# A change to a kernel

A Trainium2 kernel in Tile. Each change is traced through the code before it is run; then its result is given, and at the end why.

## The inputs

From the reference program:

~~~python
D_MODEL = 1024
BATCH = 1
SEQ = 256
DEPTH = 2
HEAD_DIM = 64
N_MIXERS = 4
GROUP_WIDTH = D_MODEL // N_MIXERS
N_GROUP_HEADS = GROUP_WIDTH // HEAD_DIM
DIFF_HALF = HEAD_DIM // 2
ROPE_THETA = 10000.0
MAX_POS_OFFSET = 4096
Q_BLOCK = 128
MOBA_BLOCK = 256
MOBA_TOPK = 3
MOBA_Q_BLOCK = 32
NSA_CMP_LEN = 32
NSA_CMP_STRIDE = 16
NSA_CMP_HIDDEN = 256
NSA_SEL_BLOCK = 64
NSA_SEL_TOPK = 16
NSA_WINDOW = 512
NSA_N_BRANCH = 3
D_FF = 3584
N_EXPERTS = 8
TOP_K = 2
MOE_ROW_BLOCK = 256
PLE_DIM = 256
LN_EPS = 1e-5
RMS_EPS = 1e-5
DEEPNORM_ALPHA = (2 * DEPTH) ** 0.25
DEEPNORM_BETA = (8 * DEPTH) ** -0.25
IN_SPLITS = (GROUP_WIDTH,) * 10 + (HEAD_DIM,) * 6 + (N_GROUP_HEADS * NSA_N_BRANCH,)
N_IN = sum(IN_SPLITS)
kernel_name = 'hymba_style_sb_diff_moba_nsa_deepnorm_moe'
_drawn_inputs = setup_inputs
def setup_inputs(seed: int = 0) -> dict:
    key = jax.random.key(seed)
    ks = jax.random.split(key, 24)
    f32 = jnp.float32
    n_dense = (DEPTH + 1) // 2
    n_moe = DEPTH // 2
    def nrm(k, shape, scale):
        return jax.random.normal(k, shape, f32) * scale
    offsets = jax.random.randint(ks[2], (BATCH, 1), 0, MAX_POS_OFFSET, dtype=jnp.int32)
    return {
        'x': nrm(ks[0], (BATCH, SEQ, D_MODEL), 1.0),
        'p': nrm(ks[1], (DEPTH, BATCH, SEQ, PLE_DIM), 1.0),
        'positions': offsets + jnp.arange(SEQ, dtype=jnp.int32)[None, :],
        'w_in': nrm(ks[3], (DEPTH, D_MODEL, N_IN), D_MODEL ** -0.5),
        'w_out': nrm(ks[4], (DEPTH, D_MODEL, D_MODEL), D_MODEL ** -0.5 * DEEPNORM_BETA),
        'ln_mix_g': 1.0 + nrm(ks[5], (DEPTH, D_MODEL), 0.02),
        'ln_mix_b': nrm(ks[6], (DEPTH, D_MODEL), 0.02),
        'diff_lambda': nrm(ks[7], (DEPTH, 4, DIFF_HALF), 0.1),
        'diff_gain': 1.0 + nrm(ks[8], (DEPTH, HEAD_DIM), 0.02),
        'nsa_cmp_pos': nrm(ks[9], (DEPTH, 2, NSA_CMP_LEN, HEAD_DIM), 0.1),
        'nsa_cmp_w1': nrm(ks[10], (DEPTH, 2, NSA_CMP_LEN * HEAD_DIM, NSA_CMP_HIDDEN), (NSA_CMP_LEN * HEAD_DIM) ** -0.5),
        'nsa_cmp_w2': nrm(ks[11], (DEPTH, 2, NSA_CMP_HIDDEN, HEAD_DIM), NSA_CMP_HIDDEN ** -0.5),
        'ffn_w1': nrm(ks[12], (n_dense, D_MODEL, D_FF), D_MODEL ** -0.5),
        'ffn_w3': nrm(ks[13], (n_dense, D_MODEL, D_FF), D_MODEL ** -0.5),
        'ffn_w2': nrm(ks[14], (n_dense, D_FF, D_MODEL), D_FF ** -0.5 * DEEPNORM_BETA),
        'moe_router': nrm(ks[15], (n_moe, D_MODEL, N_EXPERTS), D_MODEL ** -0.5),
        'moe_w1': nrm(ks[16], (n_moe, N_EXPERTS, D_MODEL, D_FF), D_MODEL ** -0.5),
        'moe_w3': nrm(ks[17], (n_moe, N_EXPERTS, D_MODEL, D_FF), D_MODEL ** -0.5),
        'moe_w2': nrm(ks[18], (n_moe, N_EXPERTS, D_FF, D_MODEL), D_FF ** -0.5 * DEEPNORM_BETA),
        'ln_ffn_g': 1.0 + nrm(ks[19], (DEPTH, D_MODEL), 0.02),
        'ln_ffn_b': nrm(ks[20], (DEPTH, D_MODEL), 0.02),
        'ple_proj': nrm(ks[21], (DEPTH, PLE_DIM, D_MODEL), PLE_DIM ** -0.5),
        'ple_gate': nrm(ks[22], (DEPTH, D_MODEL, D_MODEL), D_MODEL ** -0.5),
    }
def setup_inputs(seed=0):
    import zlib
    import numpy as np
    out = dict(_drawn_inputs(seed))
    spreads = {}
    factors = {'diff_lambda': 3.629, 'diff_gain': 8.0, 'nsa_cmp_pos': 8.0}
    for name, (base, spread) in spreads.items():
        noise = np.random.default_rng([zlib.crc32(name.encode()), seed]).standard_normal(out[name].shape)
        drawn = base * np.exp(spread * noise) if base else spread * noise
        out[name] = __import__('jax').numpy.asarray(drawn.astype(out[name].dtype))
    for name, factor in factors.items():
        out[name] = (out[name] * factor).astype(out[name].dtype)
    return out
~~~

## The kernel

This version passes the check below. Parts that the changes do not touch are left out, as marked.

~~~python
import math
from contextlib import ExitStack
import numpy as np
import concourse.bass as bass
import concourse.tile as tile
from concourse import mybir
FT = mybir.dt.float32
FR = mybir.dt.float32r
BF = mybir.dt.bfloat16
I32 = mybir.dt.int32
U32 = mybir.dt.uint32
AF = mybir.ActivationFunctionType
OP = mybir.AluOpType
AX = mybir.AxisListType
S, D, DEPTH = 256, 1024, 2
NT = S // 128
KD = D // 128
N_IN = 2956
D_FF, N_EXP = 3584, 8
# ... lines 20 to 36 left out
SPLIT_BUFS = 5
UNIT = 1024
CHUNK = 2048
def build(tc, I, out):
    nc = tc.nc
    ctx = ExitStack()
    with ctx:
        body(ctx, tc, nc, I, out)
def body(ctx, tc, nc, I, out):
    consts = ctx.enter_context(tc.tile_pool(name="consts", bufs=1))
    pers = ctx.enter_context(tc.tile_pool(name="pers", bufs=1))
    wpool = ctx.enter_context(tc.tile_pool(name="wpool", bufs=1))
    psum = ctx.enter_context(tc.tile_pool(name="psum", bufs=1, space=bass.MemoryType.PSUM))
    def ps_tile(shape, tag, bufs):
        return psum.tile(shape, FT, tag=tag, name=tag, bufs=bufs)
# ... lines 52 to 55 left out
    rings = {"raw": (wpool, RAW_BUFS)}
    turn = [0]
    side = [None]
    def chunk(ring="raw", pool=None, bufs=None):
        if pool is None:
            pool, bufs = rings[ring]
        return pool.tile([128, CHUNK], FT, tag=ring, name=ring, bufs=bufs)
    def load_raw(src, shape):
        names = [n for j in range(4) for n, (_, bufs) in rings.items() if j < bufs]
        turn[0] += 1
        t = chunk(names[turn[0] % len(names)])
        n = int(np.prod(shape[1:]))
        v = t[:, :n].rearrange("p (a b) -> p a b", a=shape[1])
        if src is not None:
            nc.sync.dma_start(v, src)
        return v
    last = {}
    ahead = []
    def split_unit(v, space=None, engine=nc.vector):
        sh = [128] + list(v.shape[1:])
        n = int(np.prod(sh[1:]))
        if space is None:
            hi = wpool.tile([128, UNIT], FR, tag="whi", name="whi", bufs=SPLIT_BUFS)
            lo = wpool.tile([128, UNIT], FR, tag="wlo", name="wlo", bufs=SPLIT_BUFS)
        else:
            hi, lo = (x.bitcast(FR) for x in halves(space()))
        hi = hi[:, :n].rearrange("p (a b) -> p a b", a=sh[1])
        lo = lo[:, :n].rearrange("p (a b) -> p a b", a=sh[1])
        nc.scalar.activation(hi, v, AF.Copy)
        with ExitStack() as order:
            if ahead:
                ahead[0] -= 1
                if ahead[0] < 0:
                    order.enter_context(tc.issue_after(ahead[1].ins))
                if ahead[0] < -4:
# ... lines 91 to 104 stand in the diff
                    yield wh[:, j], wl[:, j]
    def weights_down(wd, c):
        for a in range(2):
            r0 = c * 512 + a * 256
            yield from weights(wd[r0:r0 + 256].rearrange("(p j) n -> p j n", j=2), [128, 2, D])
    def split_sb(hi, lo, src):
        ins = nc.scalar.activation(hi, src, AF.Copy)
        last["lo"] = nc.vector.tensor_sub(lo, src, hi.bitcast(FT))
        return ins
    def mm3(ps, xh, xl, wh, wl, first, last):
        nc.tensor.matmul(ps, xh, wh, start=first, stop=False)
        nc.tensor.matmul(ps, xl, wh, start=False, stop=False)
        return nc.tensor.matmul(ps, xh, wl, start=False, stop=last)
    def distance(rel):
        nc.gpsimd.iota(rel, pattern=[[1, 128]], base=0, channel_multiplier=-1)
        return rel
    rel = distance(chunk()[:, :128].bitcast(I32))
    ident = consts.tile([128, 128], FT, name="ident")
    nc.vector.tensor_scalar(ident, rel, 0.0, None, op0=OP.is_equal)
    h = pers.tile([128, NT, D], FT, name="h")
    def load_x(t):
        nc.sync.dma_start(h[:, t], I["x"][0, t * 128:(t + 1) * 128])
# ... lines 127 to 132 left out
    before = consts.tile([128, 128], BF, name="before")
    ones_b = consts.tile([128, 128], BF, name="ones_b")
    mask_c = consts.tile([128, NT, 4, NCMP], BF, name="mask_c")
    slots = consts.tile([128, 256], FT, name="slots")
# ... lines 137 to 147 left out
    def fill_constants(words):
        left = [0]
        def scratch(shape, dt):
            n = int(np.prod(shape[1:]))
            v = words[:shape[0], left[0]:left[0] + n].bitcast(dt)
            left[0] += n
            if len(shape) == 2:
                return v
            names = "abcd"[:len(shape) - 1]
            return v.rearrange(f"p ({' '.join(names)}) -> p {' '.join(names)}",
                               **{c: m for c, m in zip(names, shape[1:])})
# ... lines 159 to 164 left out
        nc.vector.tensor_scalar(before, rel, 0.0, None, op0=OP.is_gt)
        nc.vector.memset(ones_b, 1.0)
        ciot = scratch([128, NT, 4, NCMP], I32)
        nc.gpsimd.iota(ciot, pattern=[[-128, NT], [0, 4], [16, NCMP]], base=31, channel_multiplier=-1)
        nc.vector.tensor_scalar(mask_c, ciot, 0.0, NEG, op0=OP.is_gt, op1=OP.mult)
        nc.gpsimd.iota(slots, pattern=[[1, 256]], base=1, channel_multiplier=0,
# ... lines 171 to 179 left out
        nc.sync.dma_start(pos_i, I["positions"].rearrange("o (t p) -> p (o t)", p=128))
# ... lines 181 to 183 left out
        nc.sync.dma_start(invf, I["inv_freq"].to_broadcast([128, 48]))
# ... lines 185 to 199 left out
        for cs, sn, a, b in ((cosB, sinB, 0, 16), (cosC, sinC, 16, 48)):
            n = b - a
            for j in range(2):
                nc.scalar.activation(cs[:, :, j], absr[:, :, a:b], AF.Sin, bias=halfpi, scale=-1.0)
                ins = nc.scalar.activation(sn[:, :, j], ang[:, :, a:b], AF.Sin, scale=2.0 * j - 1.0)
        table("natural_log_exp_and_others", ins)
        nc.vector.memset(epsc, EPS)
        posenc = scratch([64, 128], FT)
        nc.sync.dma_start(posenc, I["nsa_cmp_pos"].rearrange("i c (l2 two) d -> (i c l2) (two d)", two=2))
# ... lines 209 to 212 left out
        nc.sync.dma_start(dl.rearrange("p i a b -> p (i a b)"),
                          I["diff_lambda"].rearrange("i a b -> (i a b)").unsqueeze(0).to_broadcast([128, 256]))
        dg = scratch([128, DEPTH, 64], FT)
        nc.sync.dma_start(dg.rearrange("p i a -> p (i a)"),
                          I["diff_gain"].rearrange("i a -> (i a)").unsqueeze(0).to_broadcast([128, 128]))
# ... lines 218 to 223 left out
        for i in range(DEPTH):
            li = 0.8 - 0.6 * math.exp(-0.3 * i)
            nc.vector.tensor_scalar(neglam[:, i:i + 1], neglam[:, i:i + 1], -li, None, op0=OP.add)
            nc.vector.tensor_scalar(gains[:, i], dg[:, i], 1.0 - li, None, op0=OP.mult)
    def turn_tile(src, n, hi, lo, t, k0=0):
        ts = slice(t * 128, (t + 1) * 128)
        for k in range(k0, n, 4):
            m = min(4, n - k)
            p = work().rearrange("p (a b) -> p a b", a=4)[:, :m]
            for j in range(m):
                nc.tensor.transpose(p[:, j], src[:, t, (k + j) * 128:(k + j + 1) * 128], ident)
            ins = split_sb(hi[:, k:k + m, ts], lo[:, k:k + m, ts], p)
        return ins
    def turned(n, tag, pool):
        return [pool.tile([128, n, S], FR, name=tag + c, tag=tag + c) for c in "hl"]
    def x_split(src, n, tag, pool=pers):
        hi, lo = turned(n, tag, pool)
# ... lines 241 to 251 stand in the diff
        for t in range(NT):
            if t and between is not None:
                between()
            ts = slice(t * 128, (t + 1) * 128)
            with ExitStack() as order:
                if after is not None:
                    order.enter_context(tc.issue_after(last[after].ins))
                for k, (wh, wl) in enumerate(parts):
                    if second is not None and (t, k) == (0, K // 2):
                        with tc.issue_after(ins.ins):
                            second[1]()
                    for f, p in enumerate(ps[t]):
                        fs = slice(f * 512, f * 512 + p.shape[1])
                        ins = mm3(p, xT[0][:, k, ts], xT[1][:, k, ts], wh[:, fs], wl[:, fs],
                                  k == 0, k == K - 1)
            last["linear"] = ins
    def ple_turn(i, pt, ph, pl):
# ... lines 269 to 276 stand in the diff
            ts = slice(t * 128, (t + 1) * 128)
            for k, (wh, wl) in enumerate(parts):
                for f in range(2):
                    fs = slice(f * 512, (f + 1) * 512)
                    mm3(ps[t][f], ph[:, k, ts], pl[:, k, ts], wh[:, fs], wl[:, fs], k == 0, k == 1)
        def bring():
            for t in range(NT):
                for f in range(2):
                    nc.scalar.activation(pp[:, t, f * 512:(f + 1) * 512], ps[t][f], AF.Copy)
        return bring
    def load_row(name, i, dst):
        nc.sync.dma_start(dst, I[name][i].unsqueeze(0).to_broadcast([128, D]))
        return dst
    def load_gb(name, i, rows):
        return [load_row(f"ln_{name}_{c}", i, r) for c, r in zip("gb", rows)]
    def halves(words):
        return words[:, :D], words[:, D:]
    def rsqrt(y, x, pool):
        n = x.shape[1]
# ... lines 296 to 299 left out
        for _ in range(3):
# ... lines 301 to 303 left out
    def table(name, after=None):
        if after is None:
            return tc.keep_in_program_order(nc.scalar.preload_act_table_set(name))
        with tc.issue_after(after.ins):
            return nc.scalar.preload_act_table_set(name)
    class Norm:
        def __init__(self, t, gb, ps, sm, z, sq):
            self.t, self.gb, self.z, self.sm = t, gb, z[t], sm[:, t]
            if ps is not None:
                for f in range(2):
                    fs = slice(f * 512, (f + 1) * 512)
                    nc.vector.scalar_tensor_tensor(h[:, t, fs], h[:, t, fs], ALPHA, ps[f], op0=OP.mult,
                                                   op1=OP.add, accum_out=self.sm[:, f:f + 1])
            self.nm = pers.tile([128, 1], FT, name="lnnm", tag="lnnm", bufs=2)
            nc.vector.tensor_scalar(self.nm, self.sm[:, 0:1], self.sm[:, 1:2], -1.0 / D, op0=OP.add, op1=OP.mult)
            self.ss = pers.tile([128, 1], FT, name="lnss", tag="lnss", bufs=2)
            nc.scalar.activation(sq, h[:, t], AF.Square, bias=self.nm, accum_out=self.ss)
        def scale(self):
            zi = nc.vector.scalar_tensor_tensor(self.z, h[:, self.t], self.nm, self.gb[0], op0=OP.add, op1=OP.mult)
            last["sqrt"] = nc.scalar.activation(self.ss, self.ss, AF.Sqrt, bias=epsc, scale=1.0 / D)
            self.rs = pers.tile([128, 1], FT, name="lnrs", tag="lnrs", bufs=2)
            nc.vector.reciprocal(self.rs, self.ss)
            return zi
        def finish(self):
            for f in range(2):
                fs = slice(f * 512, (f + 1) * 512)
                nc.vector.scalar_tensor_tensor(h[:, self.t, fs], self.z[:, fs], self.rs, self.gb[1][:, fs],
                                               op0=OP.mult, op1=OP.add)
# ... lines 332 to 341 stand in the diff
        if each is not None:
            each(0, hT)
        ps = produce and produce(1)
        if produce is not None:
            bring = meanwhile and meanwhile()
        with tc.issue_after(zi.ins):
            n1 = Norm(1, gb, ps, sm, z, sq())
        n1.scale()
        if bring is not None:
            with tc.issue_after(last["sqrt"].ins):
                bring()
        n1.finish()
        last["turn"] = turn_tile(h, KD, *hT, 1)
        if each is not None:
# ... lines 356 to 366 stand in the diff
                nc.vector.tensor_mul(sg, sg, pp[:, t, fs])
                nc.vector.tensor_add(h[:, t, fs], h[:, t, fs], sg)
                each(t, f)
    class Router:
        def __init__(self, pool):
            rw = pool.tile([128, KD, N_EXP], FT, name="rw")
            nc.sync.dma_start(rw, I["moe_router"][0].rearrange("(k p) e -> p k e", p=128))
            self.w = pool.tile([128, KD, 2, N_EXP], FR, name="rws")
            split_sb(self.w[:, :, 0], self.w[:, :, 1], rw)
            self.ps = []
        def __call__(self, t, hT):
            ts = slice(t * 128, (t + 1) * 128)
            ps = acc()[:2 * N_EXP, :128]
            for k in range(KD):
                w = self.w[:, k].rearrange("p j e -> p (j e)")
                nc.tensor.matmul(ps, w, hT[0][:, k, ts], start=k == 0, stop=False)
                nc.tensor.matmul(ps, w, hT[1][:, k, ts], start=False, stop=k == KD - 1)
            self.ps.append(ps)
    def mixer(i, hT, second=None):
        if i:
            table("natural_log_exp_and_others", last["sigmoid"])
        with tc.tile_pool(name=f"low{i}", bufs=1, reuse_waits="tile") as lp:
            with tc.tile_pool(name=f"attn{i}", bufs=1, reuse_waits="tile") as ap:
                return mixer_body(i, hT, ap, lp, second)
    def mixer_body(i, hT, ap, lp, second):
        hh, hl = hT
        win = I["w_in"][i].rearrange("(k p) n -> p k n", p=128)
        def project(c0, c1, second=None, head=(), between=None, after=None):
            n = c1 - c0
            ps = [acc() for _ in range(NT)]
            linear([[p[:, :n]] for p in ps], hT, win[:, :, c0:c1], [128, KD, n], second=second, head=head, between=between, after=after)
            pj = ap.tile([128, NT, 512], FT, name="pj", tag="pj", bufs=4)
            for t in range(NT):
                nc.scalar.activation(pj[:, t, :n], ps[t][:, :n], AF.Copy)
            return pj
        def rope(dst, src, cs, sn, H, hd):
            half = hd // 2
            sh = [128, NT, H, hd]
            for t in range(NT):
# ... lines 406 to 408 left out
                nc.vector.tensor_mul(dst[:, t], src[:, t], c)
                for j in range(2):
                    s = sn[:, t, j].unsqueeze(1).to_broadcast([128, H, half])
                    nc.vector.tensor_mul(tv[:, :, j * half:(j + 1) * half],
                                         src[:, t, :, (1 - j) * half:(2 - j) * half], s)
# ... lines 414 to 416 left out
        def qk_transpose(q, k, scale):
            qT = ap.tile([128, 2, S], FT, name="qT", tag="qT", bufs=2)
            kT = lp.tile([128, 2, S], FT, name="kT", tag="kT", bufs=2)
            for t in range(NT):
# ... lines 421 to 425 left out
                nc.scalar.activation(qT[:, :, ts], p[:, 0:2], AF.Copy, scale=scale)
                nc.vector.tensor_copy(kT[:, :, ts], p[:, 2:4])
            return qT, kT
        def half(j):
            return slice(64 * j, 64 * j + 64)
        def scores(qT, kT, rows, weigh=()):
# ... lines 432 to 435 left out
            s0 = [work()[:, :256].rearrange("p (a b) -> p a b", a=2) for _ in range(2)]
# ... lines 437 to 443 left out
            s1 = [work().rearrange("p (a b) -> p a b", a=2) for _ in range(2)]
# ... lines 445 to 452 left out
            for t, (ss, P) in enumerate(((s0, P0), (s1, P1))):
# ... lines 454 to 460 left out
                if weigh is not None:
                    for x in weigh:
                        nc.vector.tensor_mul(den[:, t], den[:, t], x[:, t])
                    nc.vector.tensor_mul(P, P, den[:, t].unsqueeze(2).to_broadcast(list(P.shape)))
            return P0, P1, den
        def p_transpose(P0, P1):
# ... lines 467 to 469 left out
            for n, (src, off, dst) in enumerate(((P0, 0, PT0[:, :, :128]), (P1, 0, PT0[:, :, 128:]),
                                                 (P1, 128, PT1))):
                p = work().rearrange("p (a b) -> p a b", a=4)
                for a in range(4):
                    nc.tensor.transpose(p[:, a], src[:, a, off:off + 128], ident)
                if n % 2:
                    nc.vector.tensor_copy(dst, p)
                else:
                    nc.scalar.activation(dst, p, AF.Copy)
# ... lines 479 to 487 left out
        def pv_turned(o, w0, w1, v):
            for b in range(2):
                for j in range(2):
                    a = 2 * b + j
                    nc.tensor.matmul(o[half(j), b], v(0, a), w0(a), start=b == 0, stop=False, skip_group_check=True)
                for j in range(2):
                    a = 2 * b + j
                    nc.tensor.matmul(o[half(j), b, 128:], v(1, a), w1(a), start=False, stop=True,
# ... lines 496 to 501 left out
        def finish(g, o):
            mh[g] = ap.tile([128, 2, S], FR, name="mh", tag="mh", bufs=4)
            ml[g] = ap.tile([128, 2, S], FR, name="ml", tag="ml", bufs=4)
            if len(o.shape) == 3:
# ... lines 506 to 511 left out
        rings.pop("side", None)
        if side[0] is not None:
# ... lines 514 to 518 left out
        G = [dp.tile([128, 16, 32], FT, name="G", tag="G", bufs=2) for _ in range(2)]
# ... lines 520 to 525 left out
        with tc.issue_after(turned_0.ins):
            pjk = project(2560, 2956, second)
        cw2 = dp.tile([128, 2, 2, 2, 64], FT, name="cw2", tag="cw2")
        for j in range(2):
            nc.sync.dma_start(cw2[:, :, :, j].rearrange("p c a d -> p (c a) d"),
                              I["nsa_cmp_w2"][i].rearrange("c (a p) d -> p (c a) d", p=128))
# ... lines 532 to 539 left out
        for j, c0 in enumerate((128, 256)):
# ... lines 541 to 553 left out
        for c in range(2):
            src = bass.AP(tensor=cmpT[c].tensor, offset=cmpT[c].offset,
                          ap=[list(cmpT[c].ap[0]), [2, 16], [16, NCMP]])
            nc.vector.tensor_add(G[c][:, :, :NCMP], src, posT[:, i, c].unsqueeze(2).to_broadcast([128, 16, NCMP]))
# ... lines 558 to 565 left out
        nc.scalar.activation(dqT, p.rearrange("p a t b -> p a (t b)"), AF.Copy, scale=0.125)
        qTD, kTD = qk_transpose(qr.rearrange("p t a d -> p t (a d)"), kk.rearrange("p t a d -> p t (a d)"), 0.125)
        oD = turned_block(acc())
        def branch(br):
            return scores(qTD, kTD[:, br:br + 1].to_broadcast([128, 2, S]), half, [gat[:, :, :, 1 + br]])
        def values(br, got):
            vc0 = (192, 320)[br]
            PT0, PT1 = p_transpose(*got[:2])
            for j in range(2):
                nc.tensor.matmul(oD[half(j)], pjk[:, 0, vc0:vc0 + 64], PT0[:, j::2], start=br == 0, stop=False,
                                 skip_group_check=True)
            for j in range(2):
                nc.tensor.matmul(oD[half(j), :, 128:], pjk[:, 1, vc0:vc0 + 64], PT1[:, j::2], start=False,
                                 stop=False, skip_group_check=True)
        got = branch(0)
        parts_c = list(weights(win[:, :, 1536:2048], [128, KD, 512]))
        hid = work()[:, :2 * 2 * NCMP].rearrange("p (c a n) -> p c a n", c=2, a=2)
        for c in range(2):
            hp = work()[:, :256]
            src = I["nsa_cmp_w1"][i, c].rearrange("(l p) n -> p l n", p=128)
            for l in range(16):
                if l % 8 == 0:
                    raw = load_raw(src[:, l:l + 8], [128, 8, 256])
                rs = slice(32 * (l % 4), 32 * (l % 4) + 32)
                nc.tensor.matmul(hp[rs], G[c][:, l], raw[:, l % 8], start=l < 4, stop=l >= 12,
                                 skip_group_check=True)
            hsb = dp.tile([128, 256], FT, name="hsb", tag="cmpT", bufs=2)
            nc.scalar.activation(hsb, hp, AF.Copy)
# ... lines 594 to 614 left out
        def meanwhile():
            nonlocal got
            with tc.issue_after(last["linear"].ins):
                values(0, got)
            got = branch(1)
        pj = project(1536, 2048, head=parts_c, between=meanwhile, after="scores")
        with tc.issue_after(last["linear"].ins):
# ... lines 622 to 649 left out
        for j in range(2):
            nc.tensor.matmul(oD[half(j)], vcmp, pcT[:, j::2], start=False, stop=True, skip_group_check=True)
# ... lines 652 to 654 left out
        aside = side[0].enter_context(tc.tile_pool(name=f"side{i}", bufs=1, side="right", reuse_waits="tile"))
# ... lines 656 to 659 left out
        P0, P1, den = scores(qT, kT, half)
# ... lines 661 to 675 left out
        for a in range(4):
            for t, (x, y) in enumerate(((A0, B0), (A1, B1))):
# ... lines 678 to 695 left out
        zs = [turned_block(work()) for _ in range(2)]
        for b in range(2):
            for j in range(2):
                nc.tensor.matmul(zs[j][:, b], kT[half(j), b, :128], qT[half(j), b], start=b == 0, stop=False,
# ... lines 700 to 703 left out
        z1 = [turned_block(work()[:, :256]) for _ in range(2)]
        for b in range(2):
            for j in range(2):
                nc.tensor.matmul(z1[j][:, b], kT[half(j), b, 128:], qT[half(j), b, 128:], start=b == 0, stop=False,
# ... lines 708 to 735 left out
        if i % 2 == 0:
            pT = [ap.tile([128, PLE // 128, S], FR, name="pT", tag="qT", bufs=2) for _ in range(2)]
            ple_turn(i, ap.tile([128, NT, PLE], FT, name="pt", tag="mo", bufs=1), *pT)
        wo = I["w_out"][i].rearrange("(k p) n -> p k n", p=128)
        ps = [[acc() for _ in range(2)] for _ in range(NT)]
# ... lines 741 to 755 left out
        else:
            rings["side"] = (aside, SIDE_RAW - 1)
            pp = aside.tile([128, NT, D], FT, name="pp")
        gb = load_gb("mix", i, [row([128, D], FT, "gb") for _ in range(2)])
        parts = {g: list(weights(wo[:, 2 * g:2 * g + 2], [128, 2, D])) for g in (1, 0)}
        def produce(t):
# ... lines 762 to 770 left out
        nT = turned(KD, "hT", pers)
# ... lines 772 to 775 left out
    def swiglu_dense(hT, late, nT, pool, w1d, w3d, w2d):
        hh, hl = hT
        with tc.tile_pool(name="ffn", bufs=1, reuse_waits="tile") as fp:
            y = [[acc() for _ in range(2)] for _ in range(NT)]
            def up(wd, c, between=None):
                ps = [work() for _ in range(NT)]
                linear([[p] for p in ps], hT,
                       wd.rearrange("(k p) n -> p k n", p=128)[:, :, c * 512:(c + 1) * 512],
                       [128, KD, 512], between=between)
                return ps
            def turn(sl):
                gh = fp.tile([128, 4, S], FR, name="gh", tag="gh", bufs=2)
                gl = fp.tile([128, 4, S], FR, name="gl", tag="gl", bufs=2)
# ... lines 789 to 795 left out
            def down(gT, c):
                parts = list(weights_down(w2d, c))
                def tile(t):
                    ts = slice(t * 128, (t + 1) * 128)
                    for j, (wh, wl) in enumerate(parts):
                        for f in range(2):
                            fs = slice(f * 512, (f + 1) * 512)
                            mm3(y[t][f], gT[0][:, j, ts], gT[1][:, j, ts], wh[:, fs], wl[:, fs],
# ... lines 804 to 807 left out
            def turn_last():
                nonlocal gT
                if sl is not None:
                    gT = turn(sl)
            for c in range(NFC + 1):
                if c == NFC - 1:
                    gb = late()
# ... lines 815 to 831 left out
            norm_turn(nT, tile, gb, None, halves(chunk("post")),
                      lambda: pool.tile([128, D], BF, name="lnsq", tag="sg", bufs=1))
    def swiglu_moe(hT, logits, closing):
        hh, hl = hT
        with tc.tile_pool(name="moe", bufs=1, reuse_waits="tile") as mp:
            hsh = mp.tile([128, NT, D], FR, name="hsh")
            hsl = mp.tile([128, NT, D], FR, name="hsl")
# ... lines 839 to 841 left out
            lgT = mp.tile([128, D], FT, name="lgT", tag="xs", bufs=1)[:2 * N_EXP, :S]
# ... lines 843 to 868 left out
            slot = mp.tile([128, NT, N_EXP], FT, name="slot")
# ... lines 870 to 874 left out
            with tc.issue_after(last["turn"].ins):
                for t in range(NT):
                    done["hs"] = split_sb(hsh[:, t], hsl[:, t], h[:, t])
            xg_h = pers.tile([128, KD, 256], FR, name="xgh", tag="hTh")
            xg_l = pers.tile([128, KD, 256], FR, name="xgl", tag="hTl")
            gate = mp.tile([128, NT, N_EXP], FT, name="gate")
# ... lines 881 to 883 left out
            over = mp.tile([128, 1], I32, name="over")
            expert = [0]
            def gates():
# ... lines 887 to 893 left out
                nc.vector.tensor_add(gate, ohe[:, :, 0], ohe[:, :, 1])
            def ranks():
# ... lines 896 to 909 left out
                for src, dst in ((slot, slot_r), (gate, gate_r)):
                    for t in range(NT):
                        tmp = words[:, 64:128].rearrange("p (a b) -> p a b", a=8)
                        nc.vector.tensor_mul(tmp, perm, src[:, t, None, :].to_broadcast([128, 8, N_EXP]))
# ... lines 914 to 918 left out
                for r, n in enumerate(PLACES):
# ... lines 920 to 923 left out
                nc.vector.tensor_scalar(over, most, 128.0, None, op0=OP.is_gt)
                for r in range(1, N_EXP):
                    expert.append(nc.values_load(ids[0:1, r:r + 1], engines=(mybir.EngineType.SP,),
                                                 min_val=0, max_val=N_EXP - 1))
            def of_expert(name, r):
                if r == 0:
                    return I[name][0, 0]
                return I[name][0, bass.ds(expert[r], 1)].rearrange("e k n -> (e k) n")
            def gather(r, n, off, half):
                small = n < 128
                sr, gr = (slot, gate) if r == 0 else (slot_r, gate_r)
                oh = mp.tile([128, NT, 128], FR, name="oh", tag="oh", bufs=1)
# ... lines 936 to 940 left out
                if off == 0 and r == 0:
                    with tc.issue_after(done["oh"].ins):
                        gates()
                        ranks()
                xs = mp.tile([128, D], FT, name="xs", tag="xs", bufs=1)
                for f in range(2):
# ... lines 947 to 951 left out
                    nc.scalar.activation(xs[:, fs], p, AF.Copy)
                if small:
                    x = mp.tile([128, KD, 64], FT, name="xe", tag="xe", bufs=1)[:, :, :n]
                    p = work()[:, :KD * n].rearrange("p (a b) -> p a b", b=n)
                    for k in range(KD):
                        nc.tensor.transpose(p[:, k], xs[:n, k * 128:(k + 1) * 128], ident[:n, :n])
                    nc.scalar.activation(x, p, AF.Copy)
                else:
                    b0 = half * 128
                    x = xg_h[:, :, b0:b0 + 128], xg_l[:, :, b0:b0 + 128]
                    for k0 in range(0, KD, 4):
# ... lines 963 to 965 left out
                        ins = split_sb(x[0][:, k0:k0 + 4], x[1][:, k0:k0 + 4], p)
                    if off == 0 and r == 0:
                        table("silu_and_others", ins)
                p = work()
                ohT = mp.tile([128, NT, 128], FR, name="ohT", tag="ohT", bufs=3)
# ... lines 971 to 975 left out
                nc.scalar.activation(ohT, p[:, :256].rearrange("p (t b) -> p t b", t=NT), AF.Copy)
# ... lines 977 to 979 left out
            class Big:
# ... lines 981 to 986 left out
                def up(self, name, c, between=None):
                    c0, n = self.cols[c]
                    ps = [work() for _ in self.banks(c)]
                    src = of_expert(name, self.r).rearrange("(k p) n -> p k n", p=128)[:, :, c0:c0 + n]
                    for k, (wh, wl) in enumerate(weights(src, [128, KD, n])):
                        if between is not None and k == 4:
                            between()
                        for f, p in enumerate(ps):
                            fs = slice(f * 512, (f + 1) * 512)
                            mm3(p, self.x[0][:, k], self.x[1][:, k], wh[:, fs], wl[:, fs], k == 0, k == KD - 1)
                    return ps
                def turn(self, g, c):
                    gh = mp.tile([128, 8, 128], FR, name="gh", tag="gh")
                    gl = mp.tile([128, 8, 128], FR, name="gl", tag="gl")
# ... lines 1001 to 1007 left out
                def down(self, gT, c):
                    if self.y is None:
                        self.y = [acc() for _ in range(2)]
                    c0, n = self.cols[c]
                    for b in range(n // 512):
                        for j, (wh, wl) in enumerate(weights_down(of_expert("moe_w2", self.r), c0 // 512 + b)):
                            for f in range(2):
                                fs = slice(f * 512, (f + 1) * 512)
                                mm3(self.y[f], gT[0][:, 4 * b + j], gT[1][:, 4 * b + j], wh[:, fs], wl[:, fs],
                                    (c, b, j) == (0, 0, 0), (c, 4 * b + j) == (len(self.cols) - 1, n // 128 - 1))
                def y_split(self, w, ys):
                    yh = mp.tile([128, D], FR, name="yh", tag="gh")
                    yl = mp.tile([128, D], FR, name="yl", tag="gl")
                    for f, y in enumerate(ys):
# ... lines 1022 to 1033 left out
            class Small(Big):
# ... lines 1035 to 1043 left out
                def up(self, name, c, between=None):
                    c0, n = self.cols[c]
                    ps = [work()[:, :w] for w in self.banks(c)]
                    src = of_expert(name, self.r).rearrange("(k p) n -> p k n", p=128)[:, :, c0:c0 + n]
                    for k in range(KD):
                        raw = load_raw(src[:, k:k + 1], [128, 1, n])
                        if between is not None and k == 4:
                            between()
                        for f, p in enumerate(ps):
                            for u in range(self.q):
                                o = u * (n // self.q) + f * 512
                                nc.tensor.matmul(p[self.rows(u)], self.x[:, k], raw[:, 0, o:o + p.shape[1]],
                                                 start=k == 0, stop=k == KD - 1, skip_group_check=True)
                    return ps
                def turn(self, g, c):
                    w = self.cols[c][1] // self.q
                    gT = mp.tile([128, 8, 128], FT, name="ge", tag="gh")
                    for j0 in range(0, w // 128, 4):
                        m = min(4, w // 128 - j0)
                        p = work().rearrange("p (a b) -> p a b", a=4)[:, :m]
                        for j in range(m):
                            o = 128 * j0 + 256 * (j // 2)
                            src = g[:, o + j % 2:o + 256:2] if o + 256 <= w else g[:, o:o + 128]
                            nc.tensor.transpose(p[:, j], src, ident)
                        nc.scalar.activation(gT[:, j0:j0 + m], p, AF.Copy)
                    return gT
                def down(self, gT, c):
                    if self.y is None:
                        self.y = acc()[:, :D // self.q]
# ... lines 1073 to 1076 left out
                    for u in range(self.q):
                        for a in range(w // 256):
                            r0 = c0 + u * w + a * 256
                            raw = load_raw(wd[r0:r0 + 256].rearrange("(p j) n -> p j n", j=2), [128, 2, D])
                            parts += [(raw[:, j], 2 * a + j, u) for j in range(2)]
                            self.multiply(gT, c, parts)
                        if w % 256 and u % 2:
                            raw = load_raw(None, [128, 2, D])
                            for j in range(2):
                                r0 = c0 + (u + j) * w - 128
                                nc.sync.dma_start(raw[:, j], wd[r0:r0 + 128])
                            parts += [(raw[:, j], w // 128 - 1, u - 1 + j) for j in range(2)]
                            self.multiply(gT, c, parts)
                def multiply(self, gT, c, parts):
                    w = D // self.q
                    for raw, j, u in parts:
                        self.left = getattr(self, "left", D_FF // 128) - 1
                        for f in range(self.q):
                            nc.tensor.matmul(self.y[self.rows(f)], gT[:, j, self.rows(u)],
                                             raw[:, f * w:(f + 1) * w], start=self.left == D_FF // 128 - 1,
                                             stop=self.left == 0, skip_group_check=True)
                    parts.clear()
                def put_back(self):
                    w = D // self.q
# ... lines 1101 to 1116 left out
            def experts(base):
                with ExitStack() as order:
                    experts_in(base, order)
            def experts_in(base, order):
                places = [128] * N_EXP if base else PLACES
                seq = STEPS if base == 0 else [(r, c) for r in range(N_EXP) for c in range(len(Big.cols))]
                first = {}
                for s, (r, c) in enumerate(seq):
# ... lines 1125 to 1127 left out
                def make(r):
                    n = places[r]
                    got = gather(r, n, PLACES[r] if base else 0, halves_[0])
# ... lines 1131 to 1137 left out
                        if f and max(f - 2, 0) == s and r not in made:
                            make(r)
                make(seq[0][0])
                if base == 0:
                    order.enter_context(tc.issue_after(done["oh"].ins))
                    order.enter_context(tc.issue_after(done["hs"].ins))
                if base == 0:
                    for t in range(NT):
                        nc.vector.tensor_scalar(h[:, t], h[:, t], ALPHA, None, op0=OP.mult)
                before_ = g = gT = None
                def turn_last():
                    nonlocal gT
                    if g is not None:
                        gT = before_[0].turn(g, before_[1])
                def finish_last():
                    ex, c = before_
                    if c == len(ex.cols) - 1:
# ... lines 1155 to 1160 stand in the diff
                        nc.scalar.activation(sl[:, f * 512:f * 512 + p.shape[1]], p, AF.Silu)
                    if before_ is not None:
                        before_[0].down(gT, before_[1])
                    elif s == 0:
                        make_for(s)
                    ps = now.up("moe_w3", c)
                    for f, p in enumerate(ps):
                        fs = slice(f * 512, f * 512 + p.shape[1])
                        nc.vector.scalar_tensor_tensor(sl[:, fs], sl[:, fs], now.gs, p, op0=OP.mult, op1=OP.mult)
                    if before_ is not None:
                        make_for(s)
                        finish_last()
                    g, before_ = sl, (now, c)
                    if s == 0 and base == 0:
                        turn_last()
                        now.down(gT, c)
# ... lines 1177 to 1189 stand in the diff
    table("natural_log_exp_and_others")
    turned_0 = turn_tile(h, KD, *hT, 0)
    second = (lambda: load_x(1), lambda: turn_tile(h, KD, *hT, 1))
    for i in range(DEPTH):
        hT, got = mixer(i, hT, None if i else second)
        with tc.tile_pool(name=f"post{i}", bufs=1, reuse_waits="tile") as pool:
            rings["post"] = (pool, POST_RAW)
            if i % 2 == 0:
                nT = turned(KD, "hG", pool)
                table("silu_and_others", last["sqrt"])
                pp = got
                swiglu_dense(hT, lambda: load_gb("ffn", i, halves(chunk("post"))), nT, pool, I["ffn_w1"][i // 2],
                             I["ffn_w3"][i // 2], I["ffn_w2"][i // 2])
            else:
                rings["early"] = (pool, EARLY_RAW)
                own = [(n,) + rings[n] for n in ("early", "post", "side") for _ in range(2)]
# ... lines 1206 to 1211 stand in the diff
                    n = PLE // 128 * S
                    words = held()
# ... lines 1214 to 1238 stand in the diff
                    hT = turned(KD, "hT", pers)
                    each = lambda t, f: turn_tile(h, 4 * f + 4, *hT, t, 4 * f)
                else:
                    each = lambda t, f: nc.sync.dma_start(
                        out[0, t * 128:(t + 1) * 128, f * 512:(f + 1) * 512], h[:, t, f * 512:(f + 1) * 512])
                ple(i, gT, pp, pool, each, kept["gate"] if i % 2 else ())
            rings.pop("post", None)
    side[0].close()
_INS = ["x", "p", "positions", "w_in", "w_out", "ln_mix_g", "ln_mix_b", "diff_lambda", "diff_gain",
        "nsa_cmp_pos", "nsa_cmp_w1", "nsa_cmp_w2", "ffn_w1", "ffn_w3", "ffn_w2", "moe_router",
        "moe_w1", "moe_w3", "moe_w2", "ln_ffn_g", "ln_ffn_b", "ple_proj", "ple_gate"]
def kernel(**inputs):
    import concourse.bacc as _bacc
    from concourse.bass_utils import run_bass_kernel_spmd as _run
    nc = _bacc.Bacc("TRN2", target_bir_lowering=False, num_devices=1)
    arrays = {name: np.ascontiguousarray(inputs[name]) for name in _INS}
    arrays["inv_freq"] = np.concatenate(
        [10000.0 ** (-np.arange(n) / n) for n in (16, 32)]).astype(np.float32)[None]
    feeds, aps = {}, {}
    for name, a in arrays.items():
        feeds[f"in_{name}_dram"] = a
        aps[name] = nc.dram_tensor(f"in_{name}_dram", a.shape, mybir.dt.from_np(a.dtype),
                                   kind="ExternalInput").ap()
    out = nc.dram_tensor("out_0_dram", (1, S, D), FT, kind="ExternalOutput").ap()
# ... lines 1263 to 1266 left out
~~~

## The check

Each version is built for the chip and then run in the instruction-level simulator with its race detector on. The run must end, and the outputs must be finite and agree with the reference within bounds. A version can fail by a data race, a semaphore race, a deadlock, NaN or inf, wrong values, a read of memory that it has not written, or a refusal by the build. The simulator fills memory that was never written with NaN and refuses most reads of bytes that still belong to an earlier tile. Tile gives a tile its slot at its first write; tiles of one tag take their slots in the order in which the code first writes them, while other ready work may be reordered; a deadlock over slots is found when the kernel is built. The race detector takes semaphore waits and drains, with what follows from them, as order. Queue order serves between TensorE's matmuls and transposes, except in the row-tile case below; on another engine it does not order a compute instruction's write after an earlier compute instruction's read, whatever the distance. It also counts as data races, when nothing orders them, two engines on one PSUM bank and 32-partition quadrant, reads included; two matmuls from different row tiles of one tiling mode into one bank and quadrant; and two Pool instructions in which different Q7 cores both read or both write the same 16 partitions, the cores being counted from each operand's start partition. A wait on an engine's compute instruction covers its earlier compute instructions. Most reads of SBUF or PSUM bytes last written under another tensor's name are refused, padding included.

## Change 1, to the kernel above

~~~diff
--- before.py
+++ after.py
@@ -91,14 +91,15 @@
                     ahead.clear()
             engine.tensor_sub(lo, v, hi.bitcast(FT))
         return hi, lo
-    def words_of(src, shape):
+    def words_of(src, shape, brought=()):
         m = UNIT // shape[2]
         r = min(m * (CHUNK // (m * shape[2])), shape[1])
+        brought = list(brought)
         for c in range(0, shape[1], r):
-            yield load_raw(src[:, c:c + r], [128, r, shape[2]])
-    def weights(src, shape, space=None):
+            yield brought.pop(0) if brought else load_raw(src[:, c:c + r], [128, r, shape[2]])
+    def weights(src, shape, space=None, brought=()):
         m = UNIT // shape[2]
-        for raw in words_of(src, shape):
+        for raw in words_of(src, shape, brought):
             for u in range(0, raw.shape[1], m):
                 wh, wl = split_unit(raw[:, u:u + m], space)
                 for j in range(m):
@@ -241,11 +242,11 @@
         for t in range(NT):
             turn_tile(src, n, hi, lo, t)
         return hi, lo
-    def linear(ps, xT, src, shape, between=None, second=None, head=(), after=None):
+    def linear(ps, xT, src, shape, between=None, second=None, head=(), after=None, brought=()):
         K = shape[1]
         parts = list(head)
         n = len(parts)
-        for part in weights(src[:, n:], [128, K - n, shape[2]]) if n < K else ():
+        for part in weights(src[:, n:], [128, K - n, shape[2]], brought=brought) if n < K else ():
             parts.append(part)
             if second is not None and len(parts) == K // 2:
                 second[0]()
@@ -269,8 +270,10 @@
         nc.sync.dma_start(pt, I["p"][i, 0].rearrange("(t p) d -> p t d", p=128))
         for t in range(NT):
             turn_tile(pt, PLE // 128, ph, pl, t)
+    def proj_rows(i):
+        return I["ple_proj"][i].rearrange("(k p) n -> p k n", p=128)
     def ple_weights(i, space=None):
-        return list(weights(I["ple_proj"][i].rearrange("(k p) n -> p k n", p=128), [128, 2, D], space))
+        return list(weights(proj_rows(i), [128, 2, D], space))
     def ple_project(parts, ph, pl, pp):
         ps = [[acc() for _ in range(2)] for _ in range(NT)]
         for t in range(NT):
@@ -332,10 +335,11 @@
     def norm_turn(hT, produce, gb, sm, z, sq, each=None, meanwhile=None):
         if sm is None:
             sm = pers.tile([128, NT, 2], FT, name="lnsm", tag="lnsm", bufs=2)
-        if produce is None:
-            bring = meanwhile()
         n0 = Norm(0, gb, produce and produce(0), sm, z, sq())
         zi = n0.scale()
+        if produce is None:
+            with tc.issue_after(zi.ins):
+                bring = meanwhile()
         n0.finish()
         turn_tile(h, KD, *hT, 0)
         ahead[:] = [AHEAD, last["lo"]]
@@ -356,11 +360,12 @@
             each(1, hT)
     def gate_weights(i, f):
         return I["ple_gate"][i].rearrange("(k p) n -> p k n", p=128)[:, :, f * 512:(f + 1) * 512]
-    def ple(i, hT, pp, pool, each, head=()):
+    def ple(i, hT, pp, pool, each, brought=()):
         for f in range(2):
             fs = slice(f * 512, (f + 1) * 512)
             ps = [acc() for _ in range(NT)]
-            linear([[p] for p in ps], hT, gate_weights(i, f), [128, KD, 512], head=() if f else head)
+            linear([[p] for p in ps], hT, gate_weights(i, f), [128, KD, 512],
+                   brought=brought[2 * f:2 * f + 2])
             for t in range(NT):
                 sg = pool.tile([128, 512], FT, name="sg", tag="sg", bufs=1)
                 last["sigmoid"] = nc.scalar.activation(sg, ps[t], AF.Sigmoid)
@@ -1155,6 +1160,8 @@
                         ex.put_back()
                 for s, (r, c) in enumerate(seq):
                     now = made[r]
+                    if s == 3 and base == 0:
+                        flag.append(nc.values_load(over[0:1, 0:1], min_val=0, max_val=1))
                     ps = now.up("moe_w1", c, turn_last)
                     sl = mp.tile([128, 1024], FT, name="sl", tag="sl")
                     for f, p in enumerate(ps):
@@ -1177,13 +1184,12 @@
                         g = before_ = None
                 turn_last()
                 before_[0].down(gT, before_[1])
-                rest = closing() if base == 0 else None
+                if base == 0:
+                    closing()
                 finish_last()
-                if rest is not None:
-                    rest()
+            flag = []
             experts(0)
-            flag = nc.values_load(over[0:1, 0:1], min_val=0, max_val=1)
-            with tc.If(flag > 0):
+            with tc.If(flag[0] > 0):
                 experts(1)
             return sums
     hT = turned(KD, "hT", pers)
@@ -1206,6 +1212,10 @@
                 kept = {}
                 def held():
                     return chunk(*own.pop(0))
+                def held_raw(src, shape):
+                    v = held().rearrange("p (a b) -> p a b", a=shape[1])
+                    nc.sync.dma_start(v, src)
+                    return v
                 def closing():
                     for n in ("early", "post", "side"):
                         del rings[n]
@@ -1214,25 +1224,27 @@
                     kept["p"] = [words[:, j * n:(j + 1) * n].rearrange("p (k s) -> p k s", s=S).bitcast(FR)
                                  for j in range(2)]
                     ple_turn(i, pool.tile([128, NT, PLE], FT, name="pt", tag="sg", bufs=1), *kept["p"])
-                    kept["proj"] = ple_weights(i, held)
-                    raw = load_raw(gate_weights(i, 0)[:, :4], [128, 4, 512])
+                    kept["raw"] = held_raw(proj_rows(i), [128, 2, D])
                     kept["gb"] = load_gb("ffn", i, halves(held()))
-                    kept["gate"] = []
-                    def split(u):
-                        wh, wl = split_unit(raw[:, u:u + 2], held, nc.gpsimd)
-                        kept["gate"] += [(wh[:, j], wl[:, j]) for j in range(2)]
-                    split(0)
-                    return lambda: split(2)
+                    kept["proj"] = [[half.bitcast(FR) for half in halves(held())] for _ in range(2)]
+                    kept["gate"] = [held_raw(gate_weights(i, 0)[:, :4], [128, 4, 512])]
+                def projected():
+                    for j, (hi, lo) in enumerate(kept["proj"]):
+                        nc.scalar.activation(hi, kept["raw"][:, j], AF.Copy)
+                        nc.vector.tensor_sub(lo, kept["raw"][:, j], hi.bitcast(FT))
+                    return ple_project(kept["proj"], *kept["p"], pp)
                 sm = swiglu_moe(hT, got, closing)
             with tc.tile_pool(name=f"gate{i}", bufs=1, reuse_waits="tile") as gp:
                 if i % 2:
                     nT = turned(KD, "hG", gp)
                     scratch = pers.tile([128, 1], FT, name="lnss", tag="lnss", bufs=2)
                     nc.scalar.activation(scratch, sm[:, 0, 0:1], AF.Sqrt, bias=epsc, scale=0.0)
+                    kept["gate"] += [load_raw(gate_weights(i, f)[:, k:k + 4], [128, 4, 512])
+                                     for f, k in ((0, 4), (1, 0))]
                     pp = chunk().rearrange("p (t d) -> p t d", t=NT)
                     norm_turn(nT, None, kept["gb"], sm, halves(chunk()),
                               lambda: pool.tile([128, D], BF, name="lnsq", tag="sg", bufs=1),
-                              meanwhile=lambda: ple_project(kept["proj"], *kept["p"], pp))
+                              meanwhile=projected)
                 table("sigmoid_and_others", last["sqrt"])
                 gT = nT
                 if i + 1 < DEPTH:
~~~

### Trace

1. Hunks in order.
 - `words_of`/`weights` gain `brought`: ready [128, 4, 512] views replace `load_raw` calls.
 - `linear` forwards `brought`.
 - `proj_rows` is factored out.
 - `norm_turn` with `produce is None` calls `meanwhile()` after `n0.scale()`, under `issue_after(zi.ins)`.
 - `ple` passes `brought[2 * f:2 * f + 2]` in place of `head`.
 - `values_load` of `over` moves to step `s == 3` of `experts_in`, through the list `flag`.
 - `closing` returns nothing, and `rest()` goes.
 - `held_raw` is new. `closing` now loads raw projection and gate words, and reserves two `proj` chunks.
 - `projected` splits those chunks later. Two further gate loads use the `raw` ring.

2. Do the brought blocks line up with k? In `words_of` with shape [128, 8, 512], m = 1024 // 512 = 2 and r = min(2 * (2048 // 1024), 8) = 4, so c = 0 and 4. `kept["gate"]` holds (f, k) = (0, 0), (0, 4), (1, 0).
 - f = 0 gets `brought[0:2]`: k 0–3, then 4–7.
 - f = 1 gets `brought[2:4]`, which is the one block (1, 0), and then `load_raw(src[:, 4:8])`.
 - Each block splits at u = 0 and 2 into views [128, 2, 512], n = 1024 = UNIT, and yields eight parts.
 The layer-0 call passes `()`, whose slices are empty, so it loads as it did. Alignment holds.

3. Do the splits fit their slots? One `linear` keeps four units of `whi`/`wlo` alive, under `SPLIT_BUFS = 5`. At f = 1 the first unit takes the fifth slot. Later ones wait for f = 0's units, whose last readers are the t = 1 matmuls, which need nothing from f = 1. In `split_unit` the `ahead` edge points to a `lo` of tile 0's turn, traced earlier. No cycle arises.

4. How many `held` chunks are taken? `own` has six entries: early, early, post, post, side, side. The new order:
 - p words: early.
 - raw projection: early.
 - `gb`: post.
 - `proj[0]`: post.
 - `proj[1]`: side.
 - gate: side.
 Six pops from six entries, two per tag. The old code also took six: one words, two projection, one `gb`, two gate. Each ring supplies the same number of simultaneously live slots.

5. The two `proj` chunks are created in `closing` but first written in `projected`. Does a later tile of the same tag, written earlier, break the order? For side, the gate DMA writes first and `proj[1]` second. The slot is given at the first write, so the sequence is gate, then `proj[1]`, one slot each. The `post` pool encloses `norm_turn`, and `aside` closes only at `side[0].close()`. Both are open at the write.

6. Who writes the bytes that are read?
 - `held_raw` views the 2048-word chunk as a = 2, b = 1024 for `proj_rows` ([128, 2, 1024]) and as a = 4, b = 512 for the gate ([128, 4, 512]). Each DMA fills the chunk.
 - `projected` writes `hi` (1024 words) by ScalarE with FR output, then `lo` by `tensor_sub` from the same raw row and `hi.bitcast(FT)`, for j = 0 and 1.
 - `ple_project` reads `wh[:, fs]`, `wl[:, fs]` with fs 0–511 and 512–1023 on two-dimensional halves: all written under those tiles.
 - `gb` halves are both loaded by `load_gb`.
 The subtraction's two SBUF inputs both start at partition 0, so the Trainium skill's VectorE hang condition on inputs starting in different quadrants is not met. Operands are FR on both sides, as in `mm3` elsewhere.

7. Can the raw ring lock up? `gate[1]`, `gate[2]`, `z` and `pp` come from it, first written in that order, since `z` is written in `scale` and `pp` only in `bring`. `RAW_BUFS` stands in an omitted line. With four slots all fit, and the later (1, 4) load takes the slot of `gate[1]` after its splits or of `z` after `finish`. With three, `pp` would wait for the splits of `gate[1]` or for `z` after `finish`. The splits read only raw words and write `whi`/`wlo`, and the only order they take from the norm is tile 0's turn, which precedes `bring`. The printed lines show no cycle.

8. `norm_turn` order: `Norm(0, ...)` takes `ps` None and `sm` given, so it needs nothing from `projected`. `zi` is on VectorE. The edge binds only the VectorE subtractions, and `zi` depends on `h`, `nm` and `gb`, not on them. `bring` is then bound and used after `n1.scale()`. With `produce` set, the other branch still binds it. PSUM: `ple_project` takes four accumulators, as before. `bring` evacuates them by ScalarE before `ple` needs two more, and `turn_tile` uses `work()`. Neither bank demand grows.

9. The moved `values_load`: is `over` written by then? `make(seq[0][0])` runs before the loop. `gather` with `off == 0 and r == 0` calls `ranks()`, which contains `nc.vector.tensor_scalar(over, most, 128.0, ...)`. The first member of `STEPS` is in omitted lines, but `make` for rank 0 must precede any rank r > 0, whose `slot_r` and `expert[r]` come from `ranks`. The read is traced after the write, and Tile supplies the wait on every engine. `flag = []` is bound before `experts(0)`, and `base == 0` limits it to one append. If `STEPS` had fewer than four members `flag[0]` would fail, but eight experts give at least eight steps.

10. Does the flag survive to `tc.If(flag[0] > 0)`? It stays live beside the seven SP values in `expert`, which `experts(1)` uses inside the `If`, so all eight overlapped on SP before too. The other engines gain only a longer lifetime.

11. Removed work: `rest()` split gate words on Pool into side chunks. Its waits go with it, and its readers came through `head`, also gone. `finish_last()` keeps its place after `closing()`. During `experts(1)` only the raw ring is used, since `closing` deleted the other three, so held data is not overwritten. The extra raw loads come after the `If`.

12. Weighing: the riskiest new access is the late first write of the `proj` chunks and their matmul reads. It is closed by six pops against six `own` entries and by `projected` writing both halves before `ple_project`. The raw ring's unseen depth remains the chief doubt. The forecast is that the version passes.

Verdict before the run: it passes the check (chance of passing: 82 in 100).

### Result

The version passed the check. It also gave the right result on a Trainium2 chip.

## Why change 1 passed

A near version deadlocked:

~~~text
DeadlockException: Deadlock detected!
Tile raw_11663 (needed by I-11621, BassTileConditionalBlock from kernel.py::1192) is waiting for a slot of tag 'raw' (without tag= or offset=, a tile's tag is its name) of pool 'wpool' (bufs=4); all of that tag's slots are held by raw_11575, raw_11582, raw_11584, raw_11586.
If the tiles on a line above must be live at the same time, raise bufs= for their tag or give some of them another tag.
  line 1270, in kernel: with tile.TileContext(nc) as tc:
~~~

From that version to this one:

~~~diff
--- before.py
+++ after.py
@@ -1213,4 +1213,8 @@
                 def held():
                     return chunk(*own.pop(0))
+                def held_raw(src, shape):
+                    v = held().rearrange("p (a b) -> p a b", a=shape[1])
+                    nc.sync.dma_start(v, src)
+                    return v
                 def closing():
                     for n in ("early", "post", "side"):
@@ -1221,9 +1225,8 @@
                                  for j in range(2)]
                     ple_turn(i, pool.tile([128, NT, PLE], FT, name="pt", tag="sg", bufs=1), *kept["p"])
-                    kept["raw"] = next(words_of(proj_rows(i), [128, 2, D]))
+                    kept["raw"] = held_raw(proj_rows(i), [128, 2, D])
                     kept["gb"] = load_gb("ffn", i, halves(held()))
                     kept["proj"] = [[half.bitcast(FR) for half in halves(held())] for _ in range(2)]
-                    kept["gate"] = [load_raw(gate_weights(i, f)[:, k:k + 4], [128, 4, 512])
-                                    for f, k in ((0, 0), (0, 4), (1, 0))]
+                    kept["gate"] = [held_raw(gate_weights(i, 0)[:, :4], [128, 4, 512])]
                 def projected():
                     for j, (hi, lo) in enumerate(kept["proj"]):
@@ -1237,6 +1240,8 @@
                     scratch = pers.tile([128, 1], FT, name="lnss", tag="lnss", bufs=2)
                     nc.scalar.activation(scratch, sm[:, 0, 0:1], AF.Sqrt, bias=epsc, scale=0.0)
-                    pp = held().rearrange("p (t d) -> p t d", t=NT)
-                    norm_turn(nT, None, kept["gb"], sm, halves(held()),
+                    kept["gate"] += [load_raw(gate_weights(i, f)[:, k:k + 4], [128, 4, 512])
+                                     for f, k in ((0, 4), (1, 0))]
+                    pp = chunk().rearrange("p (t d) -> p t d", t=NT)
+                    norm_turn(nT, None, kept["gb"], sm, halves(chunk()),
                               lambda: pool.tile([128, D], BF, name="lnsq", tag="sg", bufs=1),
                               meanwhile=projected)
~~~

The easiest break is the four-slot ring `raw` (`bufs=4` in the message) across `with tc.If(flag[0] > 0):`. The block is scheduled as one unit. `closing` has deleted the rings "early", "post" and "side", so every `load_raw` of `experts(1)` takes tag `raw`. A raw tile filled in `closing` and read only after the block cannot free its slot first.

The near version filled four there: `kept["raw"] = next(words_of(proj_rows(i), [128, 2, D]))` and three `load_raw(gate_weights(i, f)...)` blocks. Their readers, `projected` and `ple`, come after the block. The message names four holders, raw_11575, raw_11582, raw_11584 and raw_11586, likely these four, and a `BassTileConditionalBlock` waiting for raw_11663. That is a cycle, found in the build.

The passing version fills the projection and the first gate block with `held_raw`, from chunks of the other rings. The loads for `((0, 4), (1, 0))` now follow the block; the chunks for `pp` and `z`, which followed it in the near version too, now come from `raw` in place of `held()`. Reserved chunks still number six: p words, raw projection, `gb`, two for `proj`, one gate, against six entries of `own`. That a block starves when, as here, every slot of a tag it needs is held past it comes from the message and this code.

The trace in hindsight. The forecast was right. Step 11 printed the deciding facts, that `experts(1)` uses only the raw ring and that the extra loads follow the `If`, but drew from them only that held data is not overwritten. Step 7 asked about a raw lock-up only after the block. Neither counted raw tiles held across it: zero of those kept in `closing` here, four in the near version.

Step 11 is false in "`rest()` split gate words on Pool into side chunks": `split(0)` ran inside `closing`, and `rest()` ran only `split(2)`, filling one side chunk. Step 2 is false in "yields eight parts" for each block: a block of four rows gives two units of two parts, so four, and the two blocks of one `linear` give the eight; the alignment holds all the same.

The message settles step 7's doubt: four slots. Step 9 on `STEPS` and step 5 on the side ring's depth rested on left-out lines; the pass bears both out.

To carry over. When a change prefetches before a `tc.If` data read after it, count the tiles of each tag held across the block against `bufs`: if they fill it and the block has to take a new tile of that tag, the block cannot start.
